# Two-layer trunk with differential, gated-linear and memory attention and convolutional feed-forward

A Trainium2 kernel in Tile, and a series of changes to it. Each change is traced through the code, then its result is given.

The kernel runs two layers, each with a token mixer, a memory attention, an output projection and a feed-forward block. Projection operands are split into high and low `F32R` parts, and three matmuls per product accumulate in PSUM, whose banks carry the tags `mm`, `lg`, `sm` and `tp`, two banks each. PE issues in the order of the code, while, outside the `ini` pool, the scheduler orders ACT, DVE, Pool and DMA work by tracked dependencies and by the NoSync links that `in_turn` adds. Layer 0 steps through 15 groups of attention blocks, and a queue `F` feeds projection matmuls between them against a budget in microseconds. Every SBUF or PSUM tile waits for a slot of its tag, and the tracked accesses of the earlier tile decide when that slot is free.

## The inputs

The reference program's inputs, by name, type and shape:

~~~text
x: float32 [1, 512, 1024]
mem: float32 [1, 256, 1024]
rel_bias: float32 [32, 6]
attn_norm: float32 [2, 1024]
ffn_norm: float32 [2, 1024]
mem_norm: float32 [2, 1024]
w_in_diff: float32 [1, 1024, 2560]
diff_qk_norm: float32 [1, 2, 64]
diff_lambda: float32 [1, 4, 64]
diff_out_norm: float32 [1, 128]
w_in_gla: float32 [1, 1024, 2576]
gla_gate_w: float32 [1, 16, 384]
gla_gate_b: float32 [1, 384]
gla_out_norm: float32 [1, 192]
w_mem_kv: float32 [2, 1024, 512]
mem_qk_norm: float32 [2, 2, 64]
w_out: float32 [2, 1024, 1024]
w_up: float32 [2, 1024, 5632]
conv_w: float32 [2, 3, 5632]
conv_b: float32 [2, 5632]
w_down: float32 [2, 2816, 1024]
~~~

## The kernel

This version passes the check below. Parts that the changes do not touch are left out, as marked.

~~~python
import math
from bisect import bisect
from collections import deque
from contextlib import ExitStack
from itertools import cycle
import concourse.bass as bass
import concourse.tile as tile
from concourse import mybir
from concourse._compat import with_exitstack
F32 = mybir.dt.float32
F32R = mybir.dt.float32r
I32 = mybir.dt.int32
AF = mybir.ActivationFunctionType
ALU = mybir.AluOpType
AX = mybir.AxisListType
PSUM = bass.MemoryType.PSUM
DRAM = bass.MemoryType.DRAM
D = 1024
S = 512
KT = D // 128
NB = S // 128
MEM = 256
DFF = 2816
NJ = 2 * DFF // 128
EPS = 1e-6
LAM_INIT = 0.8 - 0.6 * math.exp(-0.3 * 0)
WTILE = 1024
HALVES = (6, 5)
XS = 36
WB = 6
STEPS, FILL = (8, 16), (4.65, 1.95, 1.8)
TOGETHER = (((0, 2), (0, 0)), ((0, 3),), ((0, 1), (1, 1)), ((1, 2), (1, 0)), ((1, 3),))
NT = 3 * len(TOGETHER)
PREPARE, FINISH = {4: 2, 6: 3, 9: 4, 11: 5}, {6: 0, 8: 1, 11: 2, 13: 3, 16: 4}
MLOGITS, MVALUES = {2: 0, 3: 1, 5: 2, 6: 3}, {5: 0, 8: 1}
K8 = tuple(range(KT))
C4 = tuple(range(4))
PASS = ([[(c, (0, 1, 6, 7, 2)) for c in C4], [(c, (3, 4, 5)) for c in C4]],
        [[(c, (0, 1, 2, 6, 7)) for c in (0, 1, 2)] + [(3, (0, 1, 2))],
         [(c, (3, 4, 5)) for c in (0, 1, 2)] + [(3, (6, 7, 3, 4, 5))]])
def _pieces():
    plan = []
    def piece(key, name, i, ks, *ranges):
        plan.append((key, name, i, ks, ranges))
    for l in range(2):
        if l == 0:
            w = "w_in_diff"
            piece(("qk", 0), w, 0, K8, (0, 256), (768, 1024))
            piece(("vm", 0), w, 0, K8, (1536, 1792), (2304, 2560))
            piece(("kv", 0), "w_mem_kv", 0, K8, (0, 512))
            piece(("qk", 1), w, 0, K8, (256, 512), (1024, 1280))
            piece(("v", 1), w, 0, K8, (1792, 2304))
            piece(("qk", 2), w, 0, K8, (512, 768), (1280, 1536))
            piece(("kv", 1), "w_mem_kv", 1, K8, (0, 512))
        else:
            w = "w_in_gla"
            piece(("gm", 1), w, 0, K8, (2304, 2576))
            for c in range(5):
                piece(("g", c), w, 0, K8, (512 * c, min(512 * c + 512, 2304)))
        for i, part in enumerate(PASS[l]):
            for c, ks in part:
                piece(("o", l, i, c), "w_out", l, ks, (256 * c, 256 * c + 256))
        base = 0
        for nq in HALVES:
            for q in range(base, base + nq):
                piece(("ua", l, q), "w_up", l, K8, (256 * q, 256 * q + 256))
                piece(("ug", l, q), "w_up", l, K8, (DFF + 256 * q, DFF + 256 * q + 256))
            for c in range(4):
                piece(("dn", l, base, c), "w_down", l, tuple(range(2 * base, 2 * base + 2 * nq)),
                      (256 * c, 256 * c + 256))
            base += nq
    return plan
def _blocks():
    out = []
    for key, name, i, ks, ranges in _pieces():
        w = sum(b - a for a, b in ranges)
        step = WTILE // w
        out.append([(name, i, ks[j:j + step], ranges, w) for j in range(0, len(ks), step)])
    return out
class Filler:
    def __init__(self):
        self.q = deque()
        self.credit = 0.0
    def add(self, cost, fn):
        self.q.append((cost, fn))
    def mark(self, name):
        self.q.append((0.0, name))
    def _pop(self):
        cost, fn = self.q.popleft()
        if isinstance(fn, str):
            return fn
        fn()
        self.credit -= cost
        return None
    def fill(self, us):
        self.credit = min(self.credit, 0.0) + us
        while self.q and (self.credit > 0 or isinstance(self.q[0][1], str)):
            self._pop()
    def need(self, name):
        if any(fn == name for _, fn in self.q):
            credit = self.credit
            while self._pop() != name:
                pass
            self.credit = credit
    def flush(self):
        while self.q:
            self._pop()
        self.credit = 0.0
@with_exitstack
def trunk(ctx, tc, head_d, x_t, mem_t, wpack, cols_a_d, cols_d, conv_d, gate_d, rel_bias, diff_lambda, consts, onehot, out):
    nc = tc.nc
    mm = nc.tensor.matmul
    V, A, G = nc.vector, nc.scalar, nc.gpsimd
    perm = ctx.enter_context(tc.tile_pool(name="perm", bufs=1))
    xs = ctx.enter_context(tc.tile_pool(name="xs", bufs=1))
    wp = ctx.enter_context(tc.tile_pool(name="wp", bufs=2))
    cp = ctx.enter_context(tc.tile_pool(name="cp", bufs=4))
    ps = ctx.enter_context(tc.tile_pool(name="ps", bufs=2, space=PSUM))
    dr = ctx.enter_context(tc.tile_pool(name="dr", bufs=1, space=DRAM))
    ctx.enter_context(tc.manual_schedule(engines={mybir.EngineType.PE}))
    def bank(tag):
        return ps.tile([128, 512], F32, name=f"ps_{tag}", tag=tag)
    def xtile():
        return xs.tile([128, S], F32, name="xt", tag="xs", bufs=XS)
    def split_tiles(pool=None, tag="xs", bufs=XS):
        pool = pool or xs
        return (pool.tile([128, S], F32R, name=tag + "h", tag=tag, bufs=bufs),
                pool.tile([128, S], F32R, name=tag + "l", tag=tag, bufs=bufs))
    def small(name, bufs=None):
        return cp.tile([128, 16], F32, name=name, tag=name, bufs=bufs)
    def blk(b, w=128):
        return slice(w * b, w * b + w)
    C = perm.tile([128, 512], F32, name="C")
    ident = C[:, 0:128]
    MP, MF = C[:, 128:256].bitcast(I32), C[:, 256:384].bitcast(I32)
    ones = C[:, 384:512]
    eps = perm.tile([128, 1], F32, name="eps")
    V.memset(eps, EPS)
    def transpose(dst, src):
        n = src.shape[0]
        nc.tensor.transpose(dst, src, ident[:n, :n])
    fed = {}
    def in_turn(ins, *behind):
        key = "A" if ins.ins.engine == mybir.EngineType.Activation else "V"
        if fed:
            for prev in (fed.get(key),) + behind:
                if prev is not None:
                    tc.add_manual_dep(ins.ins, prev.ins.name, mybir.DependencyInfo(
                        mybir.DependencyClass.NoSync, mybir.DependencyReason.DATA), reason="in turn")
            fed[key] = ins
        return ins
    def tables(name):
        tc.keep_in_program_order(A.preload_act_table_set(name))
    def newton(v, y, t):
        in_turn(V.tensor_mul(t, y, y))
        V.scalar_tensor_tensor(t, t, -0.5, v, op0=ALU.mult, op1=ALU.mult)
        V.scalar_tensor_tensor(y, t, 1.5, y, op0=ALU.add, op1=ALU.mult)
    def rsqrt(src, n, inv, on_dve=False, y=None, later=False):
        v, t = small("rs_v")[:, :n], small("rs_t")[:, :n]
        y = small("rs_y")[:, :n] if y is None else y
        V.tensor_scalar(v, src, inv, EPS, op0=ALU.mult, op1=ALU.add)
        if on_dve:
            V.tensor_scalar(t.bitcast(I32), v.bitcast(I32), 1, None, op0=ALU.logical_shift_right)
            V.tensor_scalar(y.bitcast(I32), t.bitcast(I32), -1.0, 1597463007.0, op0=ALU.mult, op1=ALU.add)
            newton(v, y, t)
            newton(v, y, t)
        else:
            A.activation(y, src, AF.Ln, scale=inv, bias=eps)
            A.activation(y, y, AF.Exp, scale=-0.5)
        if later:
            return y, lambda: newton(v, y, t)
        newton(v, y, t)
        return y
    plan, blocks, made = _pieces(), _blocks(), []
    at = [0]
    def split_weights(c, raw, hi, lo, pin=()):
        ins = A.copy(hi[:, c], raw[:, c]), V.tensor_sub(lo[:, c], raw[:, c], hi[:, c].bitcast(F32))
        if fed:
            in_turn(ins[0], fed.get("exp"))
            in_turn(ins[1], fed.get("sum"))
        else:
            for i in pin:
                tc.keep_in_program_order(ins[i])
    def raw_tile():
        return wp.tile([128, WTILE], F32, name="raw", tag="raw", bufs=3)
    def load_raw(raw, n):
        nc.sync.dma_start(raw[:, :n], wpack[at[0], :, :n])
        at[0] += 1
        return raw
# ... lines 190 to 192 left out
    def ahead():
        while len(raw_q) < 3 and done[0] + len(raw_q) < len(order):
            _, n, w = order[done[0] + len(raw_q)]
            raw_q.append(load_raw(raw_tile(), n * w))
    def make_block(raws=None, pin=()):
# ... lines 198 to 206 left out
        hi, lo = (wp.tile([128, WTILE], F32R, name=t, tag=t, bufs=WB) for t in ("whi", "wlo"))
# ... lines 208 to 211 left out
    used = [0]
    def weights(key, by_block=False):
        i = used[0]
        assert plan[i][0] == key, (plan[i][0], key)
        limit = first_of[i] + WB if by_block else first_of[min(i + 2, len(plan))]
        while done[0] < min(max(limit, first_of[i + 1]), len(order)):
            make_block()
        used[0] += 1
        parts, made[i] = made[i], None
        return parts
    def freed(i, k):
        if k in [sum(len(b[2]) for b in blocks[i][:j + 1]) - 1 for j in range(len(blocks[i]))] and done[0] < len(order):
            make_block(pin=(0, 1))
    def split(hi, lo, src, gain, turn=False):
        ins = (A.activation(hi, src, AF.Copy, scale=gain),
               V.scalar_tensor_tensor(lo, src, gain, hi.bitcast(F32), op0=ALU.mult, op1=ALU.subtract))
        if turn:
            in_turn(ins[0])
            in_turn(ins[1])
    F = Filler()
    def gemm(sh, sl, nb, key, w, evac, hook=None):
        got, open_ = [], {}
        piece = [q[0] for q in plan].index(key)
        def unit(b, k0, k1):
            if not got:
                got.extend(weights(key, True))
            if k0 == 0:
                open_[b] = bank("mm")[:, :w]
            p = open_[b]
            for k in range(k0, k1):
                hi, lo = got[k]
                mm(p, sh[k][:, blk(b)], hi, start=k == 0, stop=False)
                mm(p, sh[k][:, blk(b)], lo, start=False, stop=False)
                mm(p, sl[k][:, blk(b)], hi, start=False, stop=k == KT - 1)
                if b == nb - 1:
                    freed(piece, k)
            if k1 == KT:
                if hook is not None and b == 0:
                    hook()
                evac(b, open_.pop(b))
        for b in range(nb):
            for k in range(0, KT, 2):
                F.add(6 * w / 2370.0, lambda b=b, k=k: unit(b, k, k + 2))
    def product(p, parts, n, pairs, ids=None):
        ids = range(len(parts)) if ids is None else ids
        first, last = (ids[0], ids[-1]) if len(ids) == len(parts) else (0, len(parts) - 1)
        for i in ids:
            (hi, lo), (bh, bl) = parts[i], pairs[i]
            mm(p, hi[:, blk(n)], bh, start=i == first, stop=False)
            mm(p, hi[:, blk(n)], bl, start=False, stop=False)
            mm(p, lo[:, blk(n)], bh, start=False, stop=i == last)
    xT = [None] * KT
    xh, xl = [None] * KT, [None] * KT
    xres = dr.tile([KT, 128, S], F32, name="xres")
    bias_d = dr.tile([6, 640], F32, name="bias_d")
    cols_a = perm.tile([128, 32], F32, name="cols_a")
    cols = perm.tile([128, 26], F32, name="cols")
    cv = [perm.tile([128, 4, NJ], F32, name=f"cv{l}") for l in range(2)]
    nlam = perm.tile([128, 1], F32, name="nlam")
    kmT = [None, perm.tile([128, 2, MEM], F32, name="kmT1")]
    vm = [None, perm.tile([128, 2, MEM], F32, name="vm1")]
    r_x = perm.tile([128, 3, 4], F32, name="r_x")
    r_mem = perm.tile([128, 2], F32, name="r_mem")
    def col(i, t=cols):
        return t[:, i:i + 1]
# ... lines 277 to 284 left out
    def group_norm(pool, y, nb, ng, d, on_dve=False):
        ss = small("ss")
        for b in range(0, nb, 2):
            sq = xtile()[:, :2 * ng * d]
            A.activation(sq, y[:, b:b + 2].rearrange("p b n -> p (b n)"), AF.Square)
            V.reduce_sum(ss[:, b * ng:(b + 2) * ng], sq.rearrange("p (g d) -> p g d", d=d), axis=AX.X)
        r = rsqrt(ss[:, :nb * ng], nb * ng, 1.0 / d, on_dve)
        yv = y.rearrange("p b (g d) -> p (b g) d", d=d)
        V.tensor_mul(yv, yv, r.unsqueeze(2).to_broadcast([128, nb * ng, d]))
    def bias_rows(rb, oh, bs):
        for c in (slice(0, 512), slice(512, 640)):
            n = c.stop - c.start
            p = bank("lg")
            mm(p[:6, :n], rb, oh[:, c], start=True, stop=True)
            V.tensor_copy(bs[c.start // 512], p[:6, :n])
    def lam(lv, lp):
        l2 = small("l2", 1)[:, :2]
        lv4 = lv.rearrange("p (a c b) -> p a c b", a=2, c=2)
        V.tensor_mul(lp, lv4[:, :, 0], lv4[:, :, 1])
        V.reduce_sum(l2, lp, axis=AX.X)
        A.activation(l2, l2, AF.Exp)
        V.scalar_tensor_tensor(nlam, l2[:, 1:2], -LAM_INIT, l2[:, 0:1], op0=ALU.add, op1=ALU.subtract)
    tables("natural_log_exp_and_others")
    memT = [xtile() for _ in range(4)]
    first = [bank("mm"), bank("mm"), bank("sm"), bank("sm")]
    def squares(src, acc):
        sq = xtile()
        A.activation(sq, src, AF.Square)
        if acc[0] is not None:
            V.tensor_add(sq, sq, acc[0])
        acc[0] = sq
    def token_rsqrt(tag, sq, nb, y, on_dve=False):
        p = bank(tag)
        for b in range(nb):
            mm(p[:, b:b + 1], sq[:, blk(b)], ones[:, 0:1], start=True, stop=True)
        return rsqrt(p[:, :nb], nb, 1.0 / D, on_dve, y=y)
    def small_vectors():
        for c in (c_dq, c_mq(0), c_mq(1)):
            V.tensor_scalar_mul(c, c, 0.125)
        V.tensor_scalar_mul(c_do, c_do, 1.0 - LAM_INIT)
        for t in range(3):
            V.tensor_scalar_mul(c_go(t), c_go(t), 0.5)
        lam(lv, xtile()[:, 0:128].rearrange("p (a b) -> p a b", a=2))
    E = mybir.EngineType
    load = nc.sync.dma_start
    with tc.tile_pool(name="ini", bufs=1) as ip, tc.manual_schedule(engines={E.Activation, E.DVE, E.Pool, E.SP}):
        idle = ip.tile([128, 512], F32, name="idle")
        rb = ip.tile([32, 6], F32, name="rb")
        oh = ip.tile([32, 640], F32, name="oh")
# ... lines 334 to 339 left out
        raws = [ip.tile([128, WTILE], F32, name=f"raw{i}") for i in range(4)]
        for t in (blk(0, S // 2), blk(1, S // 2)):
            A.dma_start(raws[0][:, t], wpack[0, :, t])
        head = ip.tile([128, 32 + S], F32, name="head")
# ... lines 344 to 361 left out
        def operands(k):
            if k % 2 == 0:
                split_w[0] = [wp.tile([128, WTILE], F32R, name=n, tag=n, bufs=WB) for n in ("whi", "wlo")]
            c = blk(k % 2, S)
            hi, lo = split_w[0]
            xh[k], xl[k] = split_tiles()
            if k == 0:
                for t in (blk(0, S // 2), blk(1, S // 2)):
                    V.tensor_copy(hi[:, t], raws[0][:, t])
                V.tensor_sub(lo[:, c], raws[0][:, c], hi[:, c].bitcast(F32))
                for t in (blk(0, S // 2), blk(1, S // 2)):
                    split(xh[0][:, t], xl[0][:, t], xT[0][:, t], col(0, head))
            else:
                split(xh[k], xl[k], xT[k], col(k, head))
                split_weights(c, raws[k // 2], hi, lo)
            parts.append((hi[:, c], lo[:, c]))
            squares(xT[k], acc)
        operands(0)
        for k in range(KT):
# ... lines 381 to 395 left out
            hi, lo = parts[k]
            terms = (xh[k], hi), (xh[k], lo), (xl[k], hi)
            full, left, right = slice(0, S), blk(0, S // 2), blk(1, S // 2)
            todo = [(b, i, full) for b in range(NB) for i in range(3)]
            if k == 0:
                todo = [(0, 0, left), (1, 0, left), (0, 0, right), (1, 0, right)] + sorted(
                    [u for u in todo if u[:2] not in ((0, 0), (1, 0))], key=lambda u: u[1])
            for b, i, t in todo:
                xp, w = terms[i]
                mm(first[b][:, t], xp[:, blk(b)], w[:, t], start=k == 0 and i == 0 and t is not right,
                   stop=k == KT - 1 and i == 2)
    load(C[:, 0:384], consts[:, 0:384])
    for i in range(4):
# ... lines 409 to 411 left out
    mem_acc = [None]
    def mem_squares():
        for i in range(4):
            squares(memT[i], mem_acc)
        sq = mem_acc[0]
        V.tensor_add(sq[:, 0:256], sq[:, 0:256], sq[:, 256:512])
    def mem_kv(l):
        hs, ls = [None] * KT, [None] * KT
        km = [None]
        def operands(ks=range(KT)):
            if l == 0:
                mem_squares()
            if km[0] is None:
                km[0] = xtile().rearrange("p (b n) -> p b n", b=2)
            for k in ks:
                if k % 2 == 0:
                    mh, ml = split_tiles()
                c = blk(k % 2, 256)
                hs[k], ls[k] = mh[:, c], ml[:, c]
                split(hs[k], ls[k], memT[k // 2][:, c], c_mem(l, k))
        def ev(b, p):
            in_turn(A.activation(km[0][:, b], p[:, :256], AF.Copy, scale=r_mem[:, b:b + 1]))
            in_turn(A.activation(vm[l][:, b], p[:, 256:], AF.Copy, scale=r_mem[:, b:b + 1]))
        def keys(tag="lg"):
            F.need(f"kv{l}")
            p = bank(tag)
            for hp in range(2):
                for b in range(2):
                    transpose(p[:, 256 * hp + 128 * b:256 * hp + 128 * b + 128], km[0][:, b, blk(hp)])
            in_turn(A.activation(kmT[l].rearrange("p a b -> p (a b)"), p, AF.Copy, scale=c_mk(l)))
        gemm(hs, ls, 2, ("kv", l), 512, ev,
             (lambda: token_rsqrt("lg", mem_acc[0], 2, r_mem)) if l == 0 else None)
        F.add(0.0, lambda: group_norm(None, km[0], 2, 4, 64))
        F.mark(f"kv{l}")
        return operands, keys
    class MemAttn:
        def __init__(self, pool, l, qm, mix, on_dve):
            self.pool, self.l, self.qm, self.mix, self.on_dve = pool, l, qm, mix, on_dve
            self.live = {}
        def norm(self):
            group_norm(self.pool, self.qm, NB, 4, 64, self.on_dve)
        def queries(self):
            self.qT = [xtile() for _ in range(2)]
            for hp in range(2):
                p = bank("tp")
                for b in range(NB):
                    transpose(p[:, blk(b)], self.qm[:, b, blk(hp)])
                in_turn(A.activation(self.qT[hp], p, AF.Copy, scale=c_mq(self.l)))
        def logits(self, *blocks):
            banks = [(bank(tag), bank(tag)) for _, tag in zip(blocks, ("lg", "sm"))]
            for b, pl in zip(blocks, banks):
                for hp in range(2):
                    for j in range(2):
                        hh = blk(j, 64)
                        mm(pl[j][:, blk(hp, 256)], self.qT[hp][hh, blk(b)], kmT[self.l][hh, hp], start=True, stop=True)
            for b, pl in zip(blocks, banks):
                self.softmax(b, pl)
        def softmax(self, b, pl):
            sm, rc = small("smm")[:, :4], small("rcm")[:, :4]
            for j in range(2):
                nm = small("nmm")
                in_turn(V.tensor_reduce(nm[:, :2], pl[j].rearrange("p (a b) -> p a b", a=2), axis=AX.X, op=ALU.max,
                                        negate=True))
                pe = xtile()
                for hp in range(2):
                    A.activation(pe[:, blk(hp, 256)], pl[j][:, blk(hp, 256)], AF.Exp, bias=nm[:, hp:hp + 1],
                                 accum_out=sm[:, 2 * j + hp:2 * j + hp + 1])
                V.reciprocal(rc[:, blk(j, 2)], sm[:, blk(j, 2)])
                pv = pe.rearrange("p (a b) -> p a b", a=2)
                V.tensor_mul(pv, pv, rc[:, blk(j, 2)].unsqueeze(2).to_broadcast([128, 2, 256]))
                self.live[2 * b + j] = pe
        def turn(self, u):
            pe = self.live[u]
            pt = bank("tp")
            for t in range(4):
                transpose(pt[:, blk(t)], pe[:, blk(t)])
            pT = xtile()
            in_turn((V.tensor_copy if self.l or u % 2 == 0 else A.copy)(pT, pt))
            self.live[u] = pT
        def values(self, pair):
            if pair == 0:
                for hp in range(2):
                    self.mix[6 + hp] = split_tiles() if self.l else split_tiles(self.pool, "mx", 4)
            po = bank("sm")
            for b in range(2):
                pT = [self.live.pop(2 * (2 * pair + b) + j) for j in range(2)]
                for hp in range(2):
                    for kb in range(2):
                        for j in range(2):
                            mm(po[blk(j, 64), blk(2 * hp + b)], vm[self.l][:, kb, blk(2 * hp + j, 64)],
                               pT[j][:, blk(2 * hp + kb)], start=kb == 0, stop=kb == 1)
            for hp in range(2):
                mh, ml = self.mix[6 + hp]
                split(mh[:, blk(pair, 256)], ml[:, blk(pair, 256)], po[:, blk(hp, 256)], 1.0, True)
    def diff_layer(pool, mix, acc):
        r = r_x[:, 0]
        qm = pool.tile([128, NB, MEM], F32, name="qm", bufs=1)
        kmT[0] = pool.tile([128, 2, MEM], F32, name="kmT0", bufs=1)
        vm[0] = pool.tile([128, 2, MEM], F32, name="vm0", bufs=1)
        v0 = pool.tile([128, NB, 256], F32, name="v0", bufs=1)
        v12 = pool.tile([128, NB, 512], F32, name="v12", bufs=1)
        vs = [v0, v12[:, :, 0:256], v12[:, :, 256:512]]
        qk = {}
        def halves(d0, d1):
            def ev(b, p):
                in_turn(A.activation(d0[:, b], p[:, :256], AF.Copy, scale=r[:, b:b + 1]))
                in_turn(A.activation(d1[:, b], p[:, 256:], AF.Copy, scale=r[:, b:b + 1]))
            return ev
        def project_qk(pr):
            qk[pr] = (pool.tile([128, NB, 256], F32, name="qs", bufs=1),
                      pool.tile([128, NB, 256], F32, name="ks", bufs=1))
            gemm(xh, xl, NB, ("qk", pr), 512, halves(*qk[pr]))
            F.mark(f"qk{pr}")
        heads, pairs, scales = {}, {}, []
        def norms(pr, i):
            F.need(f"qk{pr}")
            group_norm(pool, qk[pr][i], NB, 4, 64)
        def prepare(h):
            pr, j = divmod(h, 2)
            t2 = []
            for src, g, nm in zip(qk[pr], (c_dq, c_dk), ("qT", "kT")):
                dst = pool.tile([128, S], F32, name=nm, bufs=3)
                p = bank("tp")
                for b in range(NB):
                    transpose(p[:, blk(b)], src[:, b, blk(j)])
                in_turn(A.activation(dst, p, AF.Copy, scale=g))
                t2.append(dst)
            if j == 0:
                pairs[pr] = dict(s2=small("smd").rearrange("p (m b) -> p m b", b=8), nm=small("nmd"), rc=small("rcd"))
            heads[h] = dict(q=t2[0], k=t2[1], v=vs[pr], j=j, left=NB)
        live = {}
        def members(t):
            pr, s = divmod(t, len(TOGETHER))
            out, at = [], 0
            for j, i in TOGETHER[s]:
                out.append((2 * pr + j, i, 4 * j + i, at))
                at += 128 * (i + 1)
            return pr, out, at
        def bias(h):
            bt = heads[h]["bt"] = pool.tile([128, S], F32, name="bt", bufs=2)
            src = bass.AP(tensor=bias_d.tensor, offset=bias_d[h].offset + 1, ap=[[1, 128], [1, 512]])
            nc.sync.dma_start(bt, src)
            G.memset(bt[0:64, 0:64], -1e30)
        def logits(t):
            pr, group, _ = members(t)
            P = pairs[pr]
            s2, nm, rc = P["s2"], P["nm"], P["rc"]
            for h, _, _, _ in group:
                if "bt" not in heads[h]:
                    bias(h)
            pls = bank("lg"), bank("lg")
            for h, i, _, at in group:
                nk = 128 * (i + 1)
                cuts = (0, nk) if i == 0 else (0, nk // 2, nk)
                for k0, k1 in zip(cuts, cuts[1:]):
                    for m in range(2):
                        hh = blk(m, 64)
                        mm(pls[m][:, at + k0:at + k1], heads[h]["q"][hh, blk(i)], heads[h]["k"][hh, k0:k1],
                           start=True, stop=True)
            e = xtile(), xtile()
            for m in range(2):
                for h, i, g, at in group:
                    c = slice(at, at + 128 * (i + 1))
                    n1 = nm[:, 8 * m + g:8 * m + g + 1]
                    in_turn(V.tensor_tensor_reduce(
                        out=e[m][:, c], in0=pls[m][:, c], in1=heads[h]["bt"][:, 127 + 128 * i::-1], scale=-1.0,
                        scalar=1e38, op0=ALU.add, op1=ALU.min, accum_out=n1))
                    fed["exp"] = A.activation(e[m][:, c], e[m][:, c], AF.Exp, scale=-1.0, bias=n1,
                                              accum_out=s2[:, m, g:g + 1])
            ids = sorted(g for _, _, g, _ in group)
            step = max(ids[-1] - ids[0], 1)
            b, lr = slice(ids[0], ids[-1] + 1, step), slice(8 + ids[0], 9 + ids[-1], step)
            V.reciprocal(rc[:, b], s2[:, 1, b])
            V.scalar_tensor_tensor(rc[:, lr], rc[:, b], nlam, s2[:, 0, b], op0=ALU.mult, op1=ALU.mult)
            for _, i, g, at in group:
                c = slice(at, at + 128 * (i + 1))
                fed["sum"] = V.scalar_tensor_tensor(e[1][:, c], e[1][:, c], rc[:, 8 + g:9 + g], e[0][:, c],
                                                    op0=ALU.mult, op1=ALU.add)
            live[t] = e[1]
        def turn(t):
            _, _, n = members(t)
            pt = bank("tp")
            for c in range(0, n, 128):
                transpose(pt[:, c:c + 128], live[t][:, c:c + 128])
            wT = xtile()
            in_turn(A.copy(wT[:, :n], pt[:, :n]))
            live[t] = wT
        def values(t):
            pr, group, _ = members(t)
            wT = live.pop(t)
            for h, i, _, at in group:
                H = heads[h]
                if "po" not in H:
                    F.need(f"v{pr}")
                    H["po"] = bank("sm")
                for kb in range(i + 1):
                    mm(H["po"][:, blk(i)], wT[:, at + 128 * kb:at + 128 * kb + 128], H["v"][:, kb, blk(H["j"])],
                       start=kb == 0, stop=kb == i)
                H["left"] -= 1
                if H["left"] == 0:
                    output(h, pairs[pr]["s2"][:, 0, 4 * H["j"]:4 * H["j"] + NB])
        def output(h, s0):
            po = heads[h]["po"]
            rs, ss, sq = small("rs0")[:, :NB], small("ss")[:, :NB], xtile()
            V.reciprocal(rs, s0)
            for b in range(NB):
                in_turn(A.activation(sq[:, blk(b)], po[:, blk(b)], AF.Square, scale=rs[:, b:b + 1],
                                     accum_out=ss[:, b:b + 1]))
            y, close = rsqrt(ss, NB, 1.0 / 128, later=True)
            def scale():
                close()
                V.tensor_mul(rs, rs, y)
                o = heads[h]["o"] = pool.tile([128, NB, 128], F32, name="o", bufs=2)
                in_turn(V.tensor_mul(o, po.rearrange("p (b d) -> p b d", d=128),
                                     rs.unsqueeze(2).to_broadcast([128, NB, 128])))
            scales.append(scale)
        def finish(h):
            p = bank("tp")
            for b in range(NB):
                transpose(p[:, blk(b)], heads[h]["o"][:, b])
            mh, ml = split_tiles()
            split(mh, ml, p, c_do, True)
            mix[h] = (mh, ml)
        qk[0] = (pool.tile([128, NB, 256], F32, name="qs", bufs=1),
                 pool.tile([128, NB, 256], F32, name="ks", bufs=1))
        ev = halves(*qk[0])
        for b in range(NB):
            ev(b, first[b])
        norms(0, 0)
        norms(0, 1)
        gemm(xh, xl, NB, ("vm", 0), 512, halves(v0, qm))
        F.mark("v0")
        ops0, keys0 = mem_kv(0)
        F.fill(12.0)
        prepare(0)
        F.fill(2.5)
        prepare(1)
        ops0()
        F.fill(5.0)
        ma = MemAttn(pool, 0, qm, mix, False)
        fed["on"] = None
        for t in range(NT + 3):
            if t == 0:
                project_qk(1)
                gemm(xh, xl, NB, ("v", 1), 512, lambda b, p: in_turn(A.activation(
                    v12[:, b], p, AF.Copy, scale=r[:, b:b + 1])))
                F.mark("v1")
                project_qk(2)
            if t == 4:
                ops1, keys1 = mem_kv(1)
            if 4 <= t < 8:
                ops1((2 * t - 8, 2 * t - 7))
            if t == 2:
                keys0("tp")
            if t == 14:
                keys1("tp")
            if t == 10:
                load_x(x_t)
                out_proj(0, mix, 0, None)
            if t == 16:
                rest = out_proj(0, mix, 1, acc, 5)
            f = FILL[bisect(STEPS, t)]
            new = t == 5
            if t in PREPARE and t > 4:
                prepare(PREPARE[t])
            if t < NT and not new:
                logits(t)
            if t in FINISH:
                finish(FINISH[t])
            if 0 <= t - 2 < NT:
                values(t - 2)
            if t < NT and new:
                logits(t)
            F.fill(f)
            if 0 <= t - 1 < NT:
                turn(t - 1)
            while scales:
                scales.pop()()
            if t - 1 in MLOGITS:
                ma.turn(2 * MLOGITS[t - 1])
            if t in MVALUES:
                ma.values(MVALUES[t])
            if t in MLOGITS:
                ma.logits(MLOGITS[t])
            if t == NT + 2:
                F.flush()
            if t == 0:
                F.need("v0")
                ma.norm()
            F.fill(f / 2)
            if t == 4:
                prepare(PREPARE[t])
            if t in (3, 7):
                norms((t + 1) // 4, 0)
                norms((t + 1) // 4, 1)
            F.fill(f / 2)
            if t - 1 in MLOGITS:
                ma.turn(2 * MLOGITS[t - 1] + 1)
            if t == 1:
                ma.queries()
            if t == NT + 2:
                finish(5)
        fed.clear()
        rest()
        F.flush()
    def gla_layer(pool, mix, acc):
        r = r_x[:, 2]
        qm = pool.tile([128, NB, MEM], F32, name="qm", bufs=1)
        q = pool.tile([128, NB, 384], F32, name="q", bufs=1)
        k = pool.tile([128, NB, 384], F32, name="k", bufs=1)
        v = pool.tile([128, NB, 768], F32, name="gv", bufs=1)
        rr = pool.tile([128, NB, 768], F32, name="rr", bufs=1)
        gl = pool.tile([128, NB, 16], F32, name="gl", bufs=1)
        gl3, gw3 = split_tiles()
        gl3, gw3 = gl3[:96], gw3[:96, :384]
        rq, rh = small("rq", 2), small("rh", 1)
        def scales():
            token_rsqrt("sm", acc[0], NB, r_x[:, 2], True)
            V.tensor_scalar_mul(rq[:, :NB], r, 96.0 ** -0.5)
            V.tensor_scalar_mul(rh[:, :NB], r, 0.5)
        def copy(dst, src, b, sc=r):
            A.activation(dst, src, AF.Copy, scale=sc[:, b:b + 1])
        def ev_gl(b, p):
            copy(gl[:, b], p[:, :16], b)
            copy(qm[:, b], p[:, 16:], b)
        def ev_r(b, p, off, w):
            th = xtile()[:, :w]
            d = rr[:, b, off:off + w]
            A.activation(th, p, AF.Tanh, scale=rh[:, b:b + 1])
            copy(d, p, b)
            V.scalar_tensor_tensor(d, th, 1.0, d, op0=ALU.add, op1=ALU.mult)
        def ev0(b, p):
            copy(q[:, b], p[:, :384], b, rq)
            copy(k[:, b, :128], p[:, 384:], b)
        def ev1(b, p):
            copy(k[:, b, 128:], p[:, :256], b)
            copy(v[:, b, :256], p[:, 256:], b)
# ... lines 749 to 781 left out
        for h in range(4):
# ... lines 783 to 789 left out
            sums.append(pool.tile([96, S], F32, name=f"gs{h}", bufs=1))
# ... lines 791 to 826 left out
        def products(h):
# ... lines 828 to 834 left out
            x = qx[h] = pool.tile([96, NB, 192], F32, name="qx", bufs=2)
# ... lines 836 to 842 left out
        def scores(h):
            pp = bank("lg")
            for b in range(NB):
                mm(pp[:, blk(b)], ke[:, blk(b)], qi[:, blk(b)], start=True, stop=True)
            V.copy_predicated(sv, MF.unsqueeze(1).to_broadcast([128, NB, 128]),
                              pp.rearrange("p (b n) -> p b n", b=NB))
        def past_scores(h, b2):
            pp = bank("lg")
            for b in (2 * b2, 2 * b2 + 1):
                mm(pp[:, blk(b % 2, 192)], ki[:, blk(b)], qx[h][:, b], start=True, stop=True)
            pv = pp[:, :384].rearrange("p (b c n) -> p b c n", b=2, c=3)
            V.copy_predicated(
                sv[:, 2 * b2:2 * b2 + 2].rearrange("p b (c n) -> p b c n", c=2),
                MP.rearrange("p (c n) -> p c n", c=2).unsqueeze(1).to_broadcast([128, 2, 2, 64]), pv[:, :, 0:3:2])
            A.copy(sv[0:64, 2 * b2:2 * b2 + 2, 64:128], pv[0:64, :, 1])
        def turn_keys(h):
            pt = bank("tp")
            for b in range(3):
                transpose(pt[:, blk(b, 96)], ed[:, blk(b)])
            kd[h] = pool.tile([128, 3, 96], F32, name="kd", bufs=1)
            A.copy(kd[h].rearrange("p b d -> p (b d)"), pt[:, :288])
        state = {}
        def states(h, b2):
# ... lines 866 to 871 left out
            for b in bs:
                sl = p[:96, blk(b % 2, 192)]
                sn = pool.tile([96, 192], F32, name="st", bufs=4)
# ... lines 875 to 879 left out
        def outputs(h, b2):
            hv = blk(h, 192)
            if b2 == 0:
                o_[h] = pool.tile([128, NB, 192], F32, name="go", bufs=2)
            po = bank("sm")
            for b in (2 * b2, 2 * b2 + 1):
                oc = blk(b % 2, 192)
                mm(po[:, oc], s[:, blk(b)], v[:, b, hv], start=True, stop=b == 0)
                if b:
                    mm(po[:, oc], qx[h][:, b, 0:128], state[b - 1], start=False, stop=True)
            A.copy(o_[h][:, 2 * b2:2 * b2 + 2].rearrange("p b d -> p (b d)"), po[:, :384])
        def gate(pair):
            F.need(f"r{pair}")
            for h in (2 * pair, 2 * pair + 1):
                V.tensor_mul(rr[:, :, blk(h, 192)], rr[:, :, blk(h, 192)], o_[h])
        def finish(pair):
            for t in range(3 * pair, 3 * pair + 3):
                p = bank("tp")
                for b in range(NB):
                    transpose(p[:, blk(b)], rr[:, b, blk(t)])
                mh, ml = split_tiles()
                split(mh, ml, p, c_go(t % 3))
                mix[t] = (mh, ml)
                F.fill(1.2)
# ... lines 904 to 909 left out
        for h in range(4):
# ... lines 911 to 926 left out
            outputs(h, 1)
            group_norm(pool, o_[h], NB, 1, 192, True)
            F.fill(f)
            if h == 2:
                finish(0)
                load_x(xres)
                out_proj(1, mix, 0, None)
        gate(1)
        F.fill(5.6)
        finish(1)
        F.flush()
    def load_x(src):
        for k in range(KT):
            xT[k] = xtile()
            nc.sync.dma_start(xT[k], src[k])
    def update(n, p, gain, acc):
        in_turn(V.tensor_add(xT[n], xT[n], p))
        if gain is None:
            return
        xh[n], xl[n] = split_tiles()
        split(xh[n], xl[n], xT[n], gain(n))
        squares(xT[n], acc)
    def out_proj(l, mix, part, acc, late=None):
        got, kk = {}, dict(PASS[l][part])
        turns = cycle(("mm", "mm", "sm", "sm") if late is not None else ("mm", "sm") if acc else ("mm",))
        def unit(n, i):
            c, ks = n // 2, kk[n // 2]
            if i == 0:
                if c not in got:
                    got[c] = weights(("o", l, part, c))
                got["p", n] = bank(next(turns))
            p = got["p", n]
            product(p, got[c], n % 2, [mix[k] for k in ks], (i,))
            if i == len(ks) - 1:
                update(n, p, None if acc is None else (lambda k: c_ffn(l, k)), acc)
        def give(units):
            for u in units:
                F.add(0.65, lambda u=u: unit(*u))
        units = [(2 * c + n, i) for c, ks in PASS[l][part] for n in range(2) for i in range(len(ks))]
        if (l, part) == (0, 0):
            units[:10] = sorted(units[:10], key=lambda u: u[1] // 2)
        if late is None:
            return give(units)
        early = [u for u in units if u[0] < 4 and kk[u[0] // 2][u[1]] != late]
        give([u for u in early if u[0] < 3])
        return lambda: give([u for u in early if u[0] == 3] + [u for u in units if u not in early])
    def ffn(pool, l, acc):
        rB = pool.tile([128, S], F32, name="rB", bufs=1)
        us = [pool.tile([128, S + 128], F32, name=f"u{i}", bufs=1)[:, :S + 2] for i in range(4)]
# ... lines 976 to 978 left out
        def up(parts, n):
            i = nu[0]
            nu[0] += 1
            p = bank("mm" if i % 4 < 2 else "sm")
            product(p, parts, n, list(zip(xh, xl)))
            return p, us[i % 4]
        def conv(p, u, j):
            V.tensor_mul(u[:, 2:], p, rB)
            c = pool.tile([128, S], F32, name="cvo", bufs=6)
            A.activation(c, u[:, 2:], AF.Identity, scale=cv[l][:, 2, j:j + 1], bias=cv[l][:, 3, j:j + 1])
            V.scalar_tensor_tensor(c, u[:, 1:S + 1], cv[l][:, 1, j:j + 1], c, op0=ALU.mult, op1=ALU.add)
            V.scalar_tensor_tensor(c, u[:, 0:S], cv[l][:, 0, j:j + 1], c, op0=ALU.mult, op1=ALU.add)
            return c
        def row_scales(sq):
            p = bank("tp")
            mm(p, ones, sq, start=True, stop=True)
            v, t = xtile(), xtile()
            A.activation(rB, p, AF.Ln, scale=1.0 / D, bias=eps)
            V.tensor_scalar(v, p, 1.0 / D, EPS, op0=ALU.mult, op1=ALU.add)
            A.activation(rB, rB, AF.Exp, scale=-0.5)
            newton(v, rB, t)
# ... lines 1000 to 1042 left out
    for l in range(2):
        with tc.tile_pool(name=f"at{l}", bufs=2) as pool:
# ... lines 1045 to 1052 left out
        with tc.tile_pool(name=f"ff{l}", bufs=2) as pool:
# ... lines 1054 to 1070 left out
def kernel(**inputs):
# ... lines 1072 to 1079 left out
    def wide(a, n):
        return a.reshape(n, 128).T
# ... lines 1082 to 1107 left out
    for name, a in layouts.items():
        a = np.ascontiguousarray(a)
        arrays[f"in_{name}_dram"] = a
        args.append(nc.dram_tensor(f"in_{name}_dram", a.shape, mybir.dt.from_np(a.dtype),
                                   kind="ExternalInput").ap())
    args.append(nc.dram_tensor("out_0_dram", (KT, 128, S), F32, kind="ExternalOutput").ap())
# ... lines 1114 to 1118 left out
~~~

## The check

Each version is built for the chip and then run in the instruction-level simulator with its race detector on. The run must end, and the outputs must be finite and agree with the reference within bounds. A version can fail by a data race (a PSUM bank conflict among them), a semaphore race, a deadlock, NaN or inf, wrong values, a read of memory that it has not written, or a refusal by the build. The simulator fills memory that was never written with NaN and refuses most reads of bytes that still belong to an earlier tile. Tile gives a tile its slot at its first write; tiles of one tag take their slots in the order in which the code first writes them, while other ready work may be reordered; a deadlock over slots is found when the kernel is built.

## Change 1, to the kernel above

~~~diff
--- before.py
+++ after.py
@@ -438,7 +438,7 @@
             for hp in range(2):
                 for b in range(2):
                     transpose(p[:, 256 * hp + 128 * b:256 * hp + 128 * b + 128], km[0][:, b, blk(hp)])
-            in_turn(A.activation(kmT[l].rearrange("p a b -> p (a b)"), p, AF.Copy, scale=c_mk(l)))
+            A.activation(kmT[l].rearrange("p a b -> p (a b)"), p, AF.Copy, scale=c_mk(l))
         gemm(hs, ls, 2, ("kv", l), 512, ev,
              (lambda: token_rsqrt("lg", mem_acc[0], 2, r_mem)) if l == 0 else None)
         F.add(0.0, lambda: group_norm(None, km[0], 2, 4, 64))
@@ -456,7 +456,7 @@
                 p = bank("tp")
                 for b in range(NB):
                     transpose(p[:, blk(b)], self.qm[:, b, blk(hp)])
-                in_turn(A.activation(self.qT[hp], p, AF.Copy, scale=c_mq(self.l)))
+                A.activation(self.qT[hp], p, AF.Copy, scale=c_mq(self.l))
         def logits(self, *blocks):
             banks = [(bank(tag), bank(tag)) for _, tag in zip(blocks, ("lg", "sm"))]
             for b, pl in zip(blocks, banks):
@@ -470,8 +470,8 @@
             sm, rc = small("smm")[:, :4], small("rcm")[:, :4]
             for j in range(2):
                 nm = small("nmm")
-                in_turn(V.tensor_reduce(nm[:, :2], pl[j].rearrange("p (a b) -> p a b", a=2), axis=AX.X, op=ALU.max,
-                                        negate=True))
+                V.tensor_reduce(nm[:, :2], pl[j].rearrange("p (a b) -> p a b", a=2), axis=AX.X, op=ALU.max,
+                                negate=True)
                 pe = xtile()
                 for hp in range(2):
                     A.activation(pe[:, blk(hp, 256)], pl[j][:, blk(hp, 256)], AF.Exp, bias=nm[:, hp:hp + 1],
@@ -486,9 +486,9 @@
             for t in range(4):
                 transpose(pt[:, blk(t)], pe[:, blk(t)])
             pT = xtile()
-            in_turn((V.tensor_copy if self.l or u % 2 == 0 else A.copy)(pT, pt))
+            (V.tensor_copy if self.l or u % 2 == 0 else A.copy)(pT, pt)
             self.live[u] = pT
-        def values(self, pair):
+        def values(self, pair, tag="sm"):
             if pair == 0:
                 for hp in range(2):
                     self.mix[6 + hp] = split_tiles() if self.l else split_tiles(self.pool, "mx", 4)
~~~

The change drops the `in_turn` wrapper from the key, query, row-maximum and transposed-weight instructions of `mem_kv` and `MemAttn`, and gives `values` an unused `tag` parameter. Two things are to be checked: whether the `lg`, `sm` and `tp` banks are still released in an order that the PE's program order can wait for, and whether the `xs` tiles `qT`, `pe` and `pT` still get slots.

`in_turn` adds only NoSync edges, each from a wrapped ACT or DVE instruction back to the one wrapped before it on its engine, or to the `exp` or `sum` that `split_weights` names. Every `ps` tag has two banks. `keys0("tp")`, each half of `queries` and each `turn` fill one `tp` bank with four transposes, and the one copy out is traced directly after them. `ma.logits` with one block zips only `"lg"`, so it takes two `lg` banks, and `softmax` traces all their readers in the same call. `sm` serves `values`, whose `split` keeps its wrapper. No reader of these banks needs work that PE issues later, so PE's next request can wait for it.

`xs` has 36 slots. Requests for `qT`, `pe` and `pT` stand in unchanged code order, and first writes keep that order, so an `Exp` that is ready sooner cannot overtake an older tile. The releasing accessors are unchanged: `turn` for `pe`, `values` for `pT`, `logits` for `qT`. Remaining links skip to an older member of the chain, an order the longer chain already implied. No wait is added, so no circle can arise. `tag` is read nowhere.

Verdict: it passes the check.

Result: the version passed the check.

## Change 2, to the kernel above

~~~diff
--- before.py
+++ after.py
@@ -534,7 +534,7 @@
                 p = bank("tp")
                 for b in range(NB):
                     transpose(p[:, blk(b)], src[:, b, blk(j)])
-                in_turn(A.activation(dst, p, AF.Copy, scale=g))
+                A.activation(dst, p, AF.Copy, scale=g)
                 t2.append(dst)
             if j == 0:
                 pairs[pr] = dict(s2=small("smd").rearrange("p (m b) -> p m b", b=8), nm=small("nmd"), rc=small("rcd"))
@@ -573,11 +573,11 @@
                 for h, i, g, at in group:
                     c = slice(at, at + 128 * (i + 1))
                     n1 = nm[:, 8 * m + g:8 * m + g + 1]
-                    in_turn(V.tensor_tensor_reduce(
+                    V.tensor_tensor_reduce(
                         out=e[m][:, c], in0=pls[m][:, c], in1=heads[h]["bt"][:, 127 + 128 * i::-1], scale=-1.0,
-                        scalar=1e38, op0=ALU.add, op1=ALU.min, accum_out=n1))
-                    fed["exp"] = A.activation(e[m][:, c], e[m][:, c], AF.Exp, scale=-1.0, bias=n1,
-                                              accum_out=s2[:, m, g:g + 1])
+                        scalar=1e38, op0=ALU.add, op1=ALU.min, accum_out=n1)
+                    A.activation(e[m][:, c], e[m][:, c], AF.Exp, scale=-1.0, bias=n1,
+                                 accum_out=s2[:, m, g:g + 1])
             ids = sorted(g for _, _, g, _ in group)
             step = max(ids[-1] - ids[0], 1)
             b, lr = slice(ids[0], ids[-1] + 1, step), slice(8 + ids[0], 9 + ids[-1], step)
@@ -585,8 +585,8 @@
             V.scalar_tensor_tensor(rc[:, lr], rc[:, b], nlam, s2[:, 0, b], op0=ALU.mult, op1=ALU.mult)
             for _, i, g, at in group:
                 c = slice(at, at + 128 * (i + 1))
-                fed["sum"] = V.scalar_tensor_tensor(e[1][:, c], e[1][:, c], rc[:, 8 + g:9 + g], e[0][:, c],
-                                                    op0=ALU.mult, op1=ALU.add)
+                V.scalar_tensor_tensor(e[1][:, c], e[1][:, c], rc[:, 8 + g:9 + g], e[0][:, c],
+                                       op0=ALU.mult, op1=ALU.add)
             live[t] = e[1]
         def turn(t):
             _, _, n = members(t)
@@ -594,7 +594,7 @@
             for c in range(0, n, 128):
                 transpose(pt[:, c:c + 128], live[t][:, c:c + 128])
             wT = xtile()
-            in_turn(A.copy(wT[:, :n], pt[:, :n]))
+            A.copy(wT[:, :n], pt[:, :n])
             live[t] = wT
         def values(t):
             pr, group, _ = members(t)
~~~

The change removes `in_turn` from the evacuations in `prepare` and `turn` and the reductions in `logits`, and stops setting `fed["exp"]` and `fed["sum"]`. Two things are to be checked: whether `split_weights` orders its `whi` and `wlo` writes safely when `fed.get` returns None, and whether tracked dependencies alone order every access to `e`, `nm`, `s2` and the `lg` banks.

`fed["on"] = None` keeps `fed` non-empty, so `split_weights` still enters `if fed:`. `fed.get("exp")` and `fed.get("sum")` return None, and `in_turn` skips them through `if prev is not None`. `V.tensor_sub` reads the `hi[:, c]` that `A.copy` writes, a tracked dependency that is guarded by a semaphore. `whi` and `wlo` have `WB = 6` slots each, reused only after the matmuls that read them. A NoSync edge carries no semaphore, so it never guarded these writes.

In `logits` PE writes `pls[m]`. DVE reads it and writes `e[m]` and the column `n1` of `nm`. ACT reads both, rewrites `e[m]` and writes a column of `s2`. DVE reads `s2` and `e[0]` to rewrite `e[1]`, which the transposes of `turn` read. Each step names a tile that the step before wrote, so tracking alone orders the chain. `smd`, `nmd` and `rcd` hold one tile per pair, three in four slots. Only the DVE reductions read the two `lg` banks, and they need no later PE work. The diff takes waits away and adds none.

Verdict: it passes the check.

Result: the version passed the check.

## Change 3, to the kernel above

~~~diff
--- before.py
+++ after.py
@@ -28,14 +28,14 @@
 HALVES = (6, 5)
 XS = 36
 WB = 6
-STEPS, FILL = (8, 16), (4.65, 1.95, 1.8)
+STEPS, FILL = (8, 11, 16), (3.25, 3.4, 2.1, 2.2)
 TOGETHER = (((0, 2), (0, 0)), ((0, 3),), ((0, 1), (1, 1)), ((1, 2), (1, 0)), ((1, 3),))
 NT = 3 * len(TOGETHER)
-PREPARE, FINISH = {4: 2, 6: 3, 9: 4, 11: 5}, {6: 0, 8: 1, 11: 2, 13: 3, 16: 4}
-MLOGITS, MVALUES = {2: 0, 3: 1, 5: 2, 6: 3}, {5: 0, 8: 1}
+PREPARE, FINISH = {4: 2, 5: 3, 9: 4, 11: 5}, {6: 0, 8: 1, 11: 2, 13: 3, 16: 4}
+MLOGITS, MVALUES = {13: 0, 14: 1, 15: 2, 16: 3}, {16: 0}
 K8 = tuple(range(KT))
 C4 = tuple(range(4))
-PASS = ([[(c, (0, 1, 6, 7, 2)) for c in C4], [(c, (3, 4, 5)) for c in C4]],
+PASS = ([[(c, (0, 1, 2)) for c in C4], [(c, (3, 4, 6, 7, 5)) for c in C4]],
         [[(c, (0, 1, 2, 6, 7)) for c in (0, 1, 2)] + [(3, (0, 1, 2))],
          [(c, (3, 4, 5)) for c in (0, 1, 2)] + [(3, (6, 7, 3, 4, 5))]])
 def _pieces():
@@ -46,11 +46,11 @@
         if l == 0:
             w = "w_in_diff"
             piece(("qk", 0), w, 0, K8, (0, 256), (768, 1024))
-            piece(("vm", 0), w, 0, K8, (1536, 1792), (2304, 2560))
+            piece(("v", 0), w, 0, K8, (1536, 2048))
+            piece(("qk", 1), w, 0, K8, (256, 512), (1024, 1280))
             piece(("kv", 0), "w_mem_kv", 0, K8, (0, 512))
-            piece(("qk", 1), w, 0, K8, (256, 512), (1024, 1280))
-            piece(("v", 1), w, 0, K8, (1792, 2304))
             piece(("qk", 2), w, 0, K8, (512, 768), (1280, 1536))
+            piece(("vm", 2), w, 0, K8, (2048, 2560))
             piece(("kv", 1), "w_mem_kv", 1, K8, (0, 512))
         else:
             w = "w_in_gla"
@@ -419,9 +419,9 @@
         hs, ls = [None] * KT, [None] * KT
         km = [None]
         def operands(ks=range(KT)):
-            if l == 0:
-                mem_squares()
             if km[0] is None:
+                if l == 0:
+                    mem_squares()
                 km[0] = xtile().rearrange("p (b n) -> p b n", b=2)
             for k in ks:
                 if k % 2 == 0:
@@ -508,9 +508,9 @@
         qm = pool.tile([128, NB, MEM], F32, name="qm", bufs=1)
         kmT[0] = pool.tile([128, 2, MEM], F32, name="kmT0", bufs=1)
         vm[0] = pool.tile([128, 2, MEM], F32, name="vm0", bufs=1)
-        v0 = pool.tile([128, NB, 256], F32, name="v0", bufs=1)
-        v12 = pool.tile([128, NB, 512], F32, name="v12", bufs=1)
-        vs = [v0, v12[:, :, 0:256], v12[:, :, 256:512]]
+        v01 = pool.tile([128, NB, 512], F32, name="v01", bufs=1)
+        v2 = pool.tile([128, NB, 256], F32, name="v2", bufs=1)
+        vs = [v01[:, :, 0:256], v01[:, :, 256:512], v2]
         qk = {}
         def halves(d0, d1):
             def ev(b, p):
@@ -602,7 +602,7 @@
             for h, i, _, at in group:
                 H = heads[h]
                 if "po" not in H:
-                    F.need(f"v{pr}")
+                    F.need(f"v{pr // 2 * 2}")
                     H["po"] = bank("sm")
                 for kb in range(i + 1):
                     mm(H["po"][:, blk(i)], wT[:, at + 128 * kb:at + 128 * kb + 128], H["v"][:, kb, blk(H["j"])],
@@ -639,40 +639,38 @@
             ev(b, first[b])
         norms(0, 0)
         norms(0, 1)
-        gemm(xh, xl, NB, ("vm", 0), 512, halves(v0, qm))
+        gemm(xh, xl, NB, ("v", 0), 512, lambda b, p: A.activation(v01[:, b], p, AF.Copy, scale=r[:, b:b + 1]))
         F.mark("v0")
-        ops0, keys0 = mem_kv(0)
         F.fill(12.0)
         prepare(0)
         F.fill(2.5)
         prepare(1)
-        ops0()
-        F.fill(5.0)
+        F.flush()
         ma = MemAttn(pool, 0, qm, mix, False)
         fed["on"] = None
         for t in range(NT + 3):
             if t == 0:
                 project_qk(1)
-                gemm(xh, xl, NB, ("v", 1), 512, lambda b, p: in_turn(A.activation(
-                    v12[:, b], p, AF.Copy, scale=r[:, b:b + 1])))
-                F.mark("v1")
+                ops0, keys0 = mem_kv(0)
                 project_qk(2)
-            if t == 4:
+                gemm(xh, xl, NB, ("vm", 2), 512, halves(v2, qm))
+                F.mark("v2")
                 ops1, keys1 = mem_kv(1)
-            if 4 <= t < 8:
-                ops1((2 * t - 8, 2 * t - 7))
-            if t == 2:
+            if t < 4:
+                ops0((2 * t, 2 * t + 1))
+            if 8 <= t < 12:
+                ops1((2 * t - 16, 2 * t - 15))
+            if t == 12:
                 keys0("tp")
-            if t == 14:
-                keys1("tp")
-            if t == 10:
+            if t == 12:
                 load_x(x_t)
                 out_proj(0, mix, 0, None)
             if t == 16:
+                keys1("tp")
                 rest = out_proj(0, mix, 1, acc, 5)
             f = FILL[bisect(STEPS, t)]
             new = t == 5
-            if t in PREPARE and t > 4:
+            if t in (5, 11):
                 prepare(PREPARE[t])
             if t < NT and not new:
                 logits(t)
@@ -694,20 +692,23 @@
             if t in MLOGITS:
                 ma.logits(MLOGITS[t])
             if t == NT + 2:
-                F.flush()
-            if t == 0:
-                F.need("v0")
+                ma.turn(7)
+            if t == 11:
+                F.need("v2")
                 ma.norm()
             F.fill(f / 2)
-            if t == 4:
+            if t in (4, 9):
                 prepare(PREPARE[t])
-            if t in (3, 7):
-                norms((t + 1) // 4, 0)
-                norms((t + 1) // 4, 1)
+            if t in (3, 8):
+                norms((t + 2) // 5, 0)
+                norms((t + 2) // 5, 1)
             F.fill(f / 2)
-            if t - 1 in MLOGITS:
+            if t == NT + 2:
+                ma.values(1)
+                F.flush()
+            elif t - 1 in MLOGITS:
                 ma.turn(2 * MLOGITS[t - 1] + 1)
-            if t == 1:
+            if t == 12:
                 ma.queries()
             if t == NT + 2:
                 finish(5)
@@ -963,11 +964,11 @@
             for u in units:
                 F.add(0.65, lambda u=u: unit(*u))
         units = [(2 * c + n, i) for c, ks in PASS[l][part] for n in range(2) for i in range(len(ks))]
-        if (l, part) == (0, 0):
-            units[:10] = sorted(units[:10], key=lambda u: u[1] // 2)
         if late is None:
             return give(units)
         early = [u for u in units if u[0] < 4 and kk[u[0] // 2][u[1]] != late]
+        if l == 0:
+            early.sort(key=lambda u: u[1] > 1)
         give([u for u in early if u[0] < 3])
         return lambda: give([u for u in early if u[0] == 3] + [u for u in units if u not in early])
     def ffn(pool, l, acc):
~~~

The change moves layer 0's memory attention late in the head loop, regroups the value pieces and output passes, and retunes the filler. Two things are to be checked: whether `prepare(3)` is traced before the queued `qk2` evacuation claims the single `qs` and `ks` slots, and whether `ma.values(1)` writes the second halves of `mix[6]` and `mix[7]` before any `out_proj` unit reads them.

A 512-wide unit costs 6 * 512 / 2370 = 1.296, and the queue is empty when the loop begins. It then holds 16 units of `qk1`, 8 of `kv0` and 16 of `qk2`, whose first evacuation lies in unit 28, and behind them 16 of `vm2` and 8 of `kv1`. Steps 0 to 4 give 6.5 each, 32.5 in all, which pops 26 units. `if t in (5, 11)` traces `prepare(3)` before any fill of step 5, and the first fill, up to 35.75, reaches unit 28. So the last readers of pair 1's `qs` and `ks` precede the claim in PE order.

`ma.values(1)` stands after the last fill of step 17. `early.sort` puts six units on heads 3 and 4 ahead of the six that read `mix[6]` and `mix[7]`. At 0.65 a unit, 23 of part 0's 24 units are popped by the end of step 16, with credit -0.107. The fills of 2.2, 1.1 and 1.1 in step 17 pop unit 24 and three early units, then one, then two. That is exactly six. `ma.values(1)` then writes columns 256 to 511, and `F.flush()` pops the first reader.

Verdict: it passes the check.

Result: the version passed the check.

## Change 4, on top of change 3

~~~diff
--- before.py
+++ after.py
@@ -594,7 +594,7 @@
             for c in range(0, n, 128):
                 transpose(pt[:, c:c + 128], live[t][:, c:c + 128])
             wT = xtile()
-            in_turn(A.copy(wT[:, :n], pt[:, :n]))
+            A.copy(wT[:, :n], pt[:, :n])
             live[t] = wT
         def values(t):
             pr, group, _ = members(t)
@@ -602,7 +602,7 @@
             for h, i, _, at in group:
                 H = heads[h]
                 if "po" not in H:
-                    F.need(f"v{pr // 2 * 2}")
+                    F.need(f"v{pr}")
                     H["po"] = bank("sm")
                 for kb in range(i + 1):
                     mm(H["po"][:, blk(i)], wT[:, at + 128 * kb:at + 128 * kb + 128], H["v"][:, kb, blk(H["j"])],
@@ -615,22 +615,16 @@
             rs, ss, sq = small("rs0")[:, :NB], small("ss")[:, :NB], xtile()
             V.reciprocal(rs, s0)
             for b in range(NB):
-                in_turn(A.activation(sq[:, blk(b)], po[:, blk(b)], AF.Square, scale=rs[:, b:b + 1],
-                                     accum_out=ss[:, b:b + 1]))
-            y, close = rsqrt(ss, NB, 1.0 / 128, later=True)
-            def scale():
-                close()
-                V.tensor_mul(rs, rs, y)
-                o = heads[h]["o"] = pool.tile([128, NB, 128], F32, name="o", bufs=2)
-                in_turn(V.tensor_mul(o, po.rearrange("p (b d) -> p b d", d=128),
-                                     rs.unsqueeze(2).to_broadcast([128, NB, 128])))
-            scales.append(scale)
+                A.activation(sq[:, blk(b)], po[:, blk(b)], AF.Square, scale=rs[:, b:b + 1], accum_out=ss[:, b:b + 1])
+            V.tensor_mul(rs, rs, rsqrt(ss, NB, 1.0 / 128))
+            o = heads[h]["o"] = pool.tile([128, NB, 128], F32, name="o", bufs=2)
+            V.tensor_mul(o, po.rearrange("p (b d) -> p b d", d=128), rs.unsqueeze(2).to_broadcast([128, NB, 128]))
         def finish(h):
             p = bank("tp")
             for b in range(NB):
                 transpose(p[:, blk(b)], heads[h]["o"][:, b])
             mh, ml = split_tiles()
-            split(mh, ml, p, c_do, True)
+            split(mh, ml, p, c_do)
             mix[h] = (mh, ml)
         qk[0] = (pool.tile([128, NB, 256], F32, name="qs", bufs=1),
                  pool.tile([128, NB, 256], F32, name="ks", bufs=1))
@@ -949,7 +943,7 @@
         squares(xT[n], acc)
     def out_proj(l, mix, part, acc, late=None):
         got, kk = {}, dict(PASS[l][part])
-        turns = cycle(("mm", "mm", "sm", "sm") if late is not None else ("mm", "sm") if acc else ("mm",))
+        turns = cycle(("mm", "mm", "lg", "lg") if l == 0 and late is not None else ("mm", "mm", "sm", "sm") if late is not None else ("mm", "sm") if acc else ("mm",))
         def unit(n, i):
             c, ks = n // 2, kk[n // 2]
             if i == 0:
~~~

The change scales each head's output inside `output`, drops `in_turn` from `turn`, `output` and `finish`, waits on `v{pr}`, and moves some layer-0 output banks to `lg`. Two things are to be checked: whether `v01` is completely written before pair 1 reads it although no `v1` mark exists, and whether `po` and `o` slots are released in time with scaling traced inside `values`.

The evacuation of `("v", 0)` writes all 512 columns of `v01[:, b]` for four `b`, and the fills and `F.flush()` before the loop pop all 16 units. For pair 1 `F.need("v1")` finds no such entry and returns. The reads of `v01[:, :, 256:512]` start in `values(5)` at step 7, are traced after every write, and are tracked. Pair 2 needs `v2`, a mark that exists.

`output` is traced at steps 4, 6, 9, 11, 14 and 16 for heads 0 to 5, and it now contains the last read of `po` and the write of `o`. Head 2 opens its `sm` bank at step 7, after heads 0 and 1 are scaled. `o` has two slots: heads 2 to 5 write at steps 9, 11, 14 and 16, after `finish` of heads 0 to 3 at 6, 8, 11 and 13. The link in `newton` points back in the trace. The projection opens `lg` in step 17, after `ma.logits(3)` traced its readers in step 16, and no other `lg` request precedes its closing units. Every reuse follows its release.

Verdict: it passes the check.

Result: the version passed the check.

## Change 5, on top of change 3

~~~diff
--- before.py
+++ after.py
@@ -949,7 +949,7 @@
         squares(xT[n], acc)
     def out_proj(l, mix, part, acc, late=None):
         got, kk = {}, dict(PASS[l][part])
-        turns = cycle(("mm", "mm", "sm", "sm") if late is not None else ("mm", "sm") if acc else ("mm",))
+        turns = cycle(("mm", "mm", "lg", "lg") if l == 0 and late is not None else ("mm", "mm", "sm", "sm") if late is not None else ("mm", "sm") if acc else ("mm",))
         def unit(n, i):
             c, ks = n // 2, kk[n // 2]
             if i == 0:
~~~

The change makes the late output projection of layer 0 alternate between `mm` and `lg` banks instead of `mm` and `sm`. Two things are to be checked: whether every earlier `lg` tile from `logits` and `ma.logits` is released before an early unit opens one, and whether no later `lg` request precedes, in PE order, the matmuls that close the projection's open `lg` banks.

`lg` has two banks. `logits` claims both up to step 14, and `ma.logits` claims both at steps 13 to 16. The last call, block 3 at step 16, traces the maximum and the `Exp` activations of both banks inside the call, and they need no later PE work. `turns` gives `mm` to outputs 0 and 1 and `lg` to 2 and 3. At the start of step 16, 17 of part 0's 24 units are popped, and the early units queue behind the other seven. The sort places unit `(2, 0)` fifth among them, so 11 units precede it. Step 16 pops six and the first two fills of step 17 pop five, so the last fill opens the bank, after block 3.

What PE still issues in the loop is `ma.values(1)` on `sm`, the flushed early units and `finish(5)` on `tp`. `rest()` then queues output 3, which opens the second `lg` bank, and next the units of index 4 for outputs 0 to 3, which close all four. Outputs 6 and 7 ask for `lg` only after `update` has read both banks.

Verdict: it passes the check.

Result: the version passed the check.

## Change 6, on top of change 5

~~~diff
--- before.py
+++ after.py
@@ -697,7 +697,7 @@
                 F.need("v2")
                 ma.norm()
             F.fill(f / 2)
-            if t in (4, 9):
+            if t in (4, 5, 9):
                 prepare(PREPARE[t])
             if t in (3, 8):
                 norms((t + 2) // 5, 0)
~~~

The change adds step 5 to the later `prepare` call site, so head 3 is prepared at both sites in that step. Two things are to be checked: whether pair 1's `qs` and `ks` can be read by the second call given the `qk2` evacuations already traced by the filler, and whether the extra `qT`, `kT` and `tp` tiles obtain slots without waiting on later work.

Steps 0 to 4 budget 32.5 at 1.296 a unit, so 26 units are popped when step 5 starts. Its first `F.fill(f)`, up to 35.75, reaches unit 28, which evacuates block 0 of `qk2` by two `in_turn` activations into new `qs` and `ks` tiles. Both tags have `bufs=1`. The second `prepare(3)`, traced after the next fill, still reads pair 1's old tiles, so those activations wait for its transposes.

`qT` and `kT` have three slots each, and heads 0 and 1 were last read by `logits(2)` and `logits(4)`, so they suffice. `tp` has two. After unit 28, `turn(4)` fills one bank, and `in_turn(A.copy(wT[:, :n], pt[:, :n]))` is linked behind the `ks` activation. The query transposes fill the other, and their evacuation is linked behind that copy. They free the old `qs`, but not `ks`.

The key transposes need a third `tp` bank. It waits for the copy of `turn(4)`, the copy for the `ks` activation, that for the only `ks` slot, and the slot for these key transposes. The circle is closed, and PE, in program order, stops there.

Verdict: it deadlocks.

Result: the version deadlocked.

~~~text
DeadlockException: Deadlock detected!
Tile bt_1638 (needed by I-1639, InstDMACopy from kernel.py::553) is waiting for a slot of tag 'bt' (without tag= or offset=, a tile's tag is its name) of pool 'at0' (bufs=2); all of that tag's slots are held by bt_1147, bt_1316.
Tile raw_1359 (needed by I-1360, InstDMACopy from kernel.py::187) is waiting for a slot of tag 'raw' (without tag= or offset=, a tile's tag is its name) of pool 'wp' (bufs=3); all of that tag's slots are held by raw_1044, raw_1056, raw_1081.
Tile ps_tp_1208 (needed by I-1209, InstMatmult from kernel.py::141) is waiting for a slot of tag 'tp' of pool 'ps' (bufs=2); all of that tag's slots are held by ps_tp_1186, ps_tp_1201.
[cut]
~~~
